# Splitting four value tiles and their attention weights into float32r high and low parts for the attention product

A Trainium2 kernel in raw Bass, reviewed for correctness before it was run.

## The reference

~~~python
import math
import jax, jax.numpy as jnp
from jax import lax
import numpy as np
D_MODEL = 1024
BATCH = 1
SEQ = 128
DEPTH = 1
DEC_BATCH = 1
DEC_SEQ = 2048
PAST_LEN = 128
GRID_W = 64
D_MIX = D_MODEL
D_ATT = D_MIX // 2
D_CONV = D_MIX - D_ATT
HEAD_DIM = 64
V_DIM = 2 * HEAD_DIM
N_ATT_HEADS = D_ATT // V_DIM
CONV_W = 3
ROPE_FREQS = HEAD_DIM // 4
ROPE_BASE = 10000.0
Q_BLOCK = 128
EPS = 1e-6
SPLITS = (D_ATT, D_ATT, D_ATT, D_ATT, D_CONV, D_CONV, D_CONV, D_CONV)
D_IN = sum(SPLITS)
kernel_name = "hymba_diffattn_shortconv_dit_step"
def _rms(x, w):
    xf = x.astype(jnp.float32)
    y = xf * lax.rsqrt(jnp.mean(xf * xf, axis=-1, keepdims=True) + EPS)
    return (y * w.astype(jnp.float32)).astype(x.dtype)
def _modulation(cvec, w_ada, b_ada):
    m = jax.nn.silu(cvec) @ w_ada + b_ada
    return jnp.split(m, 3, axis=-1)
def _lambda_init(layer):
    return 0.8 - 0.6 * math.exp(-0.3 * layer)
def _axial_rope_tables(n):
    rows = n // GRID_W
    t = jnp.arange(rows * GRID_W)
    row = (t // GRID_W).astype(jnp.float32)
    col = (t % GRID_W).astype(jnp.float32)
    inv = 1.0 / (ROPE_BASE ** (jnp.arange(ROPE_FREQS, dtype=jnp.float32) / ROPE_FREQS))
    ang_r = row[:, None] * inv
    ang_c = col[:, None] * inv
    shp = (1, n, 1, 1, ROPE_FREQS)
    return (jnp.cos(ang_r).reshape(shp), jnp.sin(ang_r).reshape(shp),
            jnp.cos(ang_c).reshape(shp), jnp.sin(ang_c).reshape(shp))
def _rope_half(x, cos, sin):
    x1, x2 = jnp.split(x, 2, axis=-1)
    cos = cos.astype(x.dtype)
    sin = sin.astype(x.dtype)
    return jnp.concatenate([x1 * cos - x2 * sin, x2 * cos + x1 * sin], axis=-1)
def _apply_axial_rope(x, tables):
    cos_r, sin_r, cos_c, sin_c = tables
    xr, xc = jnp.split(x, 2, axis=-1)
    return jnp.concatenate([_rope_half(xr, cos_r, sin_r), _rope_half(xc, cos_c, sin_c)], axis=-1)
def _diff_attention(q, k, v, lam):
    b, nq = q.shape[0], q.shape[1]
    nblk = nq // Q_BLOCK
    qb = q.reshape(b, nblk, Q_BLOCK, N_ATT_HEADS, 2, HEAD_DIM).swapaxes(0, 1)
    scale = HEAD_DIM ** -0.5
    def one(qblk):
        s = jnp.einsum('bqhmd,bkhmd->bhmqk', qblk, k).astype(jnp.float32) * scale
        p = jax.nn.softmax(s, axis=-1)
        a = p[:, :, 0] - lam * p[:, :, 1]
        return jnp.einsum('bhqk,bkhe->bqhe', a.astype(v.dtype), v)
    out = lax.map(one, qb)
    return out.swapaxes(0, 1).reshape(b, nq, N_ATT_HEADS, V_DIM)
def _short_conv(u, w, b):
    up = jnp.pad(u, ((0, 0), (1, 1), (0, 0)))
    return up[:, :-2] * w[0] + up[:, 1:-1] * w[1] + up[:, 2:] * w[2] + b
def _project(x, shift, scale, norm_w, w_in, q_norm_w, k_norm_w):
    b, n = x.shape[0], x.shape[1]
    h = _rms(x, norm_w) * (1 + scale) + shift
    z = h @ w_in
    idx = list(np.cumsum(SPLITS)[:-1])
    q, k, v, g_att, cb, cc, ch, g_conv = jnp.split(z, idx, axis=-1)
    q = _rms(q.reshape(b, n, N_ATT_HEADS, 2, HEAD_DIM), q_norm_w)
    k = _rms(k.reshape(b, n, N_ATT_HEADS, 2, HEAD_DIM), k_norm_w)
    v = v.reshape(b, n, N_ATT_HEADS, V_DIM)
    return q, k, v, g_att, cb, cc, ch, g_conv
def _finish(x, att, g_att, cb, cc, ch, g_conv, gate, subln_w, conv_w, conv_b, w_out, lam_init):
    b, n = x.shape[0], x.shape[1]
    att = _rms(att, subln_w) * (1.0 - lam_init)
    att = att.reshape(b, n, D_ATT) * jax.nn.silu(g_att)
    conv = cb * _short_conv(cc * ch, conv_w, conv_b) * jax.nn.silu(g_conv)
    y = jnp.concatenate([att, conv], axis=-1) @ w_out
    return x + gate * y
def setup_inputs(seed: int = 0) -> dict:
    key = jax.random.key(seed)
    ks = jax.random.split(key, 20)
    f = jnp.float32
    nrm = lambda k, s, sc: jax.random.normal(k, s, f) * sc
    return {
        "x_prompt": nrm(ks[0], (BATCH, SEQ, D_MODEL), 1.0),
        "x_sample": nrm(ks[1], (DEC_BATCH, DEC_SEQ, D_MODEL), 1.0),
        "cache_k": nrm(ks[2], (DEC_BATCH, DEPTH, PAST_LEN, N_ATT_HEADS, 2, HEAD_DIM), 1.0),
        "cache_v": nrm(ks[3], (DEC_BATCH, DEPTH, PAST_LEN, N_ATT_HEADS, V_DIM), 1.0),
        "c": nrm(ks[4], (DEC_BATCH, D_MODEL), 1.0),
        "c_ctx": nrm(ks[5], (D_MODEL,), 1.0),
        "norm_w": 1.0 + nrm(ks[6], (DEPTH, D_MODEL), 0.02),
        "w_ada": nrm(ks[7], (DEPTH, D_MODEL, 3 * D_MODEL), 0.5 * D_MODEL ** -0.5),
        "b_ada": nrm(ks[8], (DEPTH, 3 * D_MODEL), 0.02),
        "w_in": nrm(ks[9], (DEPTH, D_MODEL, D_IN), D_MODEL ** -0.5),
        "q_norm_w": 1.0 + nrm(ks[10], (DEPTH, HEAD_DIM), 0.02),
        "k_norm_w": 1.0 + nrm(ks[11], (DEPTH, HEAD_DIM), 0.02),
        "lambda_q1": nrm(ks[12], (DEPTH, HEAD_DIM), 0.1),
        "lambda_k1": nrm(ks[13], (DEPTH, HEAD_DIM), 0.1),
        "lambda_q2": nrm(ks[14], (DEPTH, HEAD_DIM), 0.1),
        "lambda_k2": nrm(ks[15], (DEPTH, HEAD_DIM), 0.1),
        "subln_w": 1.0 + nrm(ks[16], (DEPTH, V_DIM), 0.02),
        "conv_w": nrm(ks[17], (DEPTH, CONV_W, D_CONV), CONV_W ** -0.5),
        "conv_b": nrm(ks[18], (DEPTH, D_CONV), 0.02),
        "w_out": nrm(ks[19], (DEPTH, D_MIX, D_MODEL), D_MIX ** -0.5),
    }
def reference(x_prompt, x_sample, cache_k, cache_v, c, c_ctx, norm_w, w_ada, b_ada, w_in,
              q_norm_w, k_norm_w, lambda_q1, lambda_k1, lambda_q2, lambda_k2, subln_w,
              conv_w, conv_b, w_out):
    rope = _axial_rope_tables(x_sample.shape[1])
    xp = x_prompt
    xs = x_sample
    new_k = []
    new_v = []
    for i in range(DEPTH):
        lam_init = _lambda_init(i)
        lam = (jnp.exp(jnp.sum(lambda_q1[i].astype(jnp.float32) * lambda_k1[i].astype(jnp.float32)))
               - jnp.exp(jnp.sum(lambda_q2[i].astype(jnp.float32) * lambda_k2[i].astype(jnp.float32)))
               + lam_init)
        sh_c, sc_c, ga_c = _modulation(c_ctx, w_ada[i], b_ada[i])
        q, k, v, g_att, cb, cc, ch, g_conv = _project(xp, sh_c, sc_c, norm_w[i], w_in[i],
                                                      q_norm_w[i], k_norm_w[i])
        new_k.append(k)
        new_v.append(v)
        att = _diff_attention(q, k, v, lam)
        xp = _finish(xp, att, g_att, cb, cc, ch, g_conv, ga_c, subln_w[i], conv_w[i], conv_b[i],
                     w_out[i], lam_init)
        sh, sc, ga = _modulation(c, w_ada[i], b_ada[i])
        q, k, v, g_att, cb, cc, ch, g_conv = _project(xs, sh[:, None], sc[:, None], norm_w[i],
                                                      w_in[i], q_norm_w[i], k_norm_w[i])
        q = _apply_axial_rope(q, rope)
        k = _apply_axial_rope(k, rope)
        k_all = jnp.concatenate([k, cache_k[:, i].astype(k.dtype)], axis=1)
        v_all = jnp.concatenate([v, cache_v[:, i].astype(v.dtype)], axis=1)
        att = _diff_attention(q, k_all, v_all, lam)
        xs = _finish(xs, att, g_att, cb, cc, ch, g_conv, ga[:, None], subln_w[i], conv_w[i],
                     conv_b[i], w_out[i], lam_init)
    new_cache_k = jnp.stack(new_k, axis=1)
    new_cache_v = jnp.stack(new_v, axis=1)
    return (xp, xs, new_cache_k, new_cache_v)
_drawn_inputs = setup_inputs
def setup_inputs(seed=0):
    import zlib
    import numpy as np
    out = dict(_drawn_inputs(seed))
    spreads = {}
    factors = {'cache_k': 8.0,
     'cache_v': 8.0,
     'norm_w': 2.843,
     'q_norm_w': 8.0,
     'k_norm_w': 2.739,
     'lambda_q1': 8.0,
     'lambda_k1': 4.597,
     'lambda_q2': 64.0,
     'lambda_k2': 8.0,
     'subln_w': 64.0,
     'conv_b': 26.682}
    for name, (base, spread) in spreads.items():
        noise = np.random.default_rng([zlib.crc32(name.encode()), seed]).standard_normal(out[name].shape)
        drawn = base * np.exp(spread * noise) if base else spread * noise
        out[name] = __import__('jax').numpy.asarray(drawn.astype(out[name].dtype))
    for name, factor in factors.items():
        out[name] = (out[name] * factor).astype(out[name].dtype)
    return out
~~~

## The kernel before

This version passed the check below.

Parts that the change does not touch are left out, as marked.

~~~python
import math
from contextlib import ExitStack
import numpy as np
import concourse.bass as bass
from concourse import mybir
F32 = mybir.dt.float32
F32R = mybir.dt.float32r
ALU = mybir.AluOpType
ACT = mybir.ActivationFunctionType
AX = mybir.AxisListType
P = 128
D = 1024
DJ = D // P
SAMPLE, PROMPT, CACHE = 2048, 128, 128
T = SAMPLE + PROMPT
KEYS = SAMPLE + CACHE
KCOLS = KEYS + PROMPT
H = 4
HD = 64
N = 512
NG = -(-T // N)
GW = -(-T // (NG * 64)) * 64
GROUPS = [(g * GW, min(GW, T - g * GW)) for g in range(NG)]
TG = NG - 1
SPLIT = SAMPLE - GROUPS[TG][0]
XG = 256
XGROUPS = [(g * XG, XG) for g in range(SAMPLE // XG)] + [(SAMPLE, PROMPT)]
XN = len(XGROUPS)
ADA = [(0, 4), (4, 8), (8, 12), (12, 14), (14, 16)]
KT = KEYS // P
TILES = T // P
EPS = 1e-6
LAM_INIT = 0.8 - 0.6 * math.exp(-0.3 * 0)
BANKS = 5
QK_UNITS = 2 * NG
CV = 5
CV_UNITS = CV * NG
QT = SAMPLE // P
NORM_AT = {2: 0, 4: 1, 5: 2, 6: 3}
ITS = H * QT // 4
TGROUPS = [(0, 4), (4, 4), (8, 4), (12, 4), (16, 1)]
PIECES = [(0, 1024), (1024, 1792), (1792, KEYS)]
WIDE = [512, 384, 384]
PARTS = [(1, 1024, 1408), (1, 1408, 1792), (2, 1792, KEYS)]
S_COMB, S_TR, S_PV, S_OUT = 1, 2, 4, 5
GATE_ROWS = [(v, o) for v in range(2) for o in range(-1, DJ)]
GATE_CUT = [0, 6, 12, 18, 18]
NT = H * QT
WO0 = 5
def wait(eng, sem, value):
    if isinstance(value, int) and value <= 0:
        return
    eng.wait_ge(sem, value)
def hymba_layer(nc, a):
    spill = {}
    for name, shape in (("k", [H, 2, P, KCOLS]), ("q", [H, 2, P, T]), ("v", [H, P, TILES, P]),
                        ("ga", [H, P, T]), ("cv", [H, 2, P, T]), ("att", [H, P, T])):
        spill[name] = nc.dram_tensor(f"spill_{name}", shape, F32, kind="Internal").ap()
    ctx = ExitStack()
    with ctx:
        def sb(name, shape, dt=F32, c=ctx):
            return c.enter_context(nc.sbuf_tensor(name, shape, dt))
        def sem(name):
            return ctx.enter_context(nc.semaphore(name))
        ps = ctx.enter_context(nc.psum_tensor("ps", [P, 8, N], F32))
        cst = sb("cst", [P, 3, P])
        ident, ones, blk = cst[:, 0], cst[:, 1], cst[:, 2]
        small = sb("small", [P, 67])
        norm_w, qk_w, subln = small[:, 0:8], small[:, 8:10], small[:, 10:11]
# ... lines 70 to 79 left out
        lamc = sb("lamc", [P, 2])
        sublns = sb("sublns", [P, 1])
        qks = sb("qks", [P, 2])
        tick = sb("tick", [P, 1])
        stt = sb("stt", [P, 2, 8, 6])
        with ExitStack() as ectx:
            sc = sb("sc", [P, DJ, 32], F32, ectx)
            lamv = sb("lamv", [P, 4, HD], F32, ectx)
            lamj = sb("lamj", [P, 2, HD], F32, ectx)
        with ExitStack() as ectx:
            qsl = sb("qsl", [P, 2, GW], F32R, ectx)
            blkr = sb("blkr", [P, P], F32R, ectx)
        cb = sb("cb", [P, D])
        cw = sb("cw", [P, 4])
        with ExitStack() as actx:
            with ExitStack() as mctx:
                wad = sb("wad", [P, 16, DJ, P], F32, mctx)
                raw2 = sb("raw2", [P, 2, DJ, P], F32, mctx)
                modr = sb("modr", [P, 16 * P], F32, mctx)
                craw = sb("craw", [P, H * P], F32, mctx)
            hT = sb("hT", [P, 2, DJ, T], F32R, actx)
            with ExitStack() as qctx:
                sb("pad2", [P, 2, 2, DJ, P], F32, qctx)
                qx = sb("qx", [P, 8, N], F32, qctx)
                xt1 = sb("xt1", [P, 2, D], F32, qctx)
# ... lines 105 to 118 left out
            ep = sb("ep", [P, 2 * H * P], F32, uctx)
            stp = sb("stp", [P, 4, 2 * H], F32, uctx)
            sb("upad3", [P, 2 * T - 2 * H * P - 8 * H + 2 * P], F32, uctx)
            vp = sb("vp", [P, H, P], F32, uctx)
        with ExitStack() as bctx:
            kb = sb("kb", [P, 2, 2, KEYS], F32R, bctx)
            qb = sb("qb", [P, 4, 2, 2, P], F32R, bctx)
            sb("epad", [P, P], F32, bctx)
            e1 = sb("e1", [P, 2, KEYS], F32, bctx)
            e0 = sb("e0", [P, 4, KEYS], F32, bctx)
            with ExitStack() as kctx:
                kp = sb("kp", [P, H, T], F32R, kctx)
            at = sb("at", [P, 2, KT, 2 * P], F32, bctx)
            vb = sb("vb", [P, KT, P], F32, bctx)
            atto = sb("atto", [P, 2, 2 * P], F32, bctx)
            sb("spad", [P, 12 * 8 + 8 * H], F32, bctx)
            worw = sb("worw", [P, 2, DJ, P], F32, bctx)
            with ExitStack() as pctx:
                sb("vpad", [P, 6 * H * P], F32, pctx)
                sb("qpad", [P, 9 * H * P - P], F32, pctx)
                qp = sb("qp", [P, 2, 2 * H, P], F32R, pctx)
            wo = sb("wo", [P, DJ, 2, DJ, P], F32R, bctx)
        with ExitStack() as cctx:
            atr = sb("atr", [P, H, N], F32, cctx)
            csr = sb("csr", [P, 4, N], F32, cctx)
            sb("pad0", [P, 2 * KEYS - 8 * N], F32, cctx)
            mixc0 = sb("mixc0", [P, 2, H, N], F32R, cctx)
            gar = sb("gar", [P, H, N], F32, cctx)
            sb("pad1", [P, 2 * KEYS + 17 * P - 12 * N], F32, cctx)
            cy = sb("cy", [P, 2, N], F32, cctx)
            with ExitStack() as rctx:
                cr2a = sb("cr2a", [P, 2, N], F32, rctx)
            csh = sb("csh", [P, 2, N], F32R, cctx)
            sb("pad2a", [P, KEYS - 4 * N], F32, cctx)
            yo = sb("yo", [P, 4, N], F32, cctx)
# ... lines 154 to 272 left out
        den_done = sem("den_done")
        rden_done = sem("rden_done")
        rl_done = sem("rl_done")
        coef_done = sem("coef_done")
        e1_done = sem("e1_done")
        e1a_done = sem("e1a_done")
        e0_done = sem("e0_done")
        a_ready = sem("a_ready")
        a1_ready = sem("a1_ready")
        t_mm = sem("t_mm")
        t_act = sem("t_act")
        t_dve = sem("t_dve")
        pv_mm = sem("pv_mm")
        att_evac = sem("att_evac")
        att_stored = [sem(f"att_stored{i}") for i in range(2)]
        c_raw = [sem(f"c_raw{i}") for i in range(2)]
        c_whi = sem("c_whi")
        c_wlo = sem("c_wlo")
        c_at = sem("c_at")
        c_ga = sem("c_ga")
        c_mix = [sem(f"c_mix{i}") for i in range(2)]
        c_x = [sem(f"c_x{i}") for i in range(2)]
        c_sq = sem("c_sq")
        c_sqh = sem("c_sqh")
        c_sql = sem("c_sql")
# ... lines 298 to 312 left out
        V_UNITS = TILES
        QK0 = V_UNITS
        CV0 = V_UNITS + H * QK_UNITS
        ALL = CV0 + H * CV_UNITS
        CHUNKS = 32
        QKC, CVC = 4, 12
        CV_SLOT = [4, 1, 0, 2, 3]
        CV_RAW = [0, 1, 0, 1, 0]
# ... lines 321 to 324 left out
        def v_tiles(g):
            return range(max(0, 2 * g - 3), 2 * g - 1) if g < XN else range(2 * g - 3, TILES)
        def trbank(g):
            cnt = TGROUPS[g][1]
            return ps[:, 5 + g % 2, 0:cnt * P] if g < 4 else ps[:, 4, 3 * P:(3 + cnt) * P]
        def early_pair(c):
            k0, k1 = PIECES[c]
            both = ps[:, 5:7, :].rearrange("p c n -> p (c n)")
            return both[:, N - WIDE[c]:N - WIDE[c] + k1 - k0]
        def early_third(m):
            return ps[:, (7, 4)[m], 0:WIDE[2]]
        def pair(c):
# ... lines 337 to 340 left out
        def _(sp):
# ... lines 342 to 372 left out
            for hl, src in ((0, vhi), (1, vlo)):
                sp.dma_start(spill["k"][:, hl, :, T:KCOLS].rearrange("h p t -> p h t"),
                             src.rearrange("p (h t) -> p h t", h=H)).then_inc(stored, 16)
            sp.wait_ge(mod_cp, len(ADA))
            sp.wait_ge(mod_tr, len(ADA))
            sp.wait_ge(w_lo, 4)
            for g in range(1, XN + 1):
# ... lines 380 to 385 left out
                if 2 <= g <= 3:
                    load_w(g + 2, g % 2)
                if g == 8:
                    sp.wait_ge(w_lo, 5)
                    load_w(6, 0)
                if g == XN:
                    sp.wait_ge(hlo_ready, XN)
                    sp.dma_start(scr[:, 0:2 * T], a["rope"]).then_inc(s_rope, 16)
                for t in v_tiles(g):
                    sp.wait_ge(z_used, t + 1)
                    sp.dma_start(spill["v"][:, :, t, :].rearrange("h p e -> p h e"),
                                 vout[t % 2].rearrange("p (h e) -> p h e", h=H)).then_inc(v_stored[t % 2], 16)
            sp.dma_start(a["new_v"], vout[(TILES - 1) % 2]).then_inc(aux_stored, 16)
            for h in range(H):
                for u in range(QK_UNITS):
                    c0, n = GROUPS[u % NG]
                    if u == 2:
                        sp.wait_ge(w_lo, 6 + 2 * h)
                        load_w(7 + 2 * h, 1)
                    if u == (7 if h < H - 1 else 5):
                        sp.wait_ge(w_lo, 7 + 2 * h)
                        load_w(8 + 2 * h, 0)
                    if h == H - 1 and u == 6:
                        sp.wait_ge(w_lo, CVC + 2)
                        load_w(CVC + 3, 1)
# ... lines 411 to 418 left out
                    for hl, src in ((0, qhi), (1, qlo)):
                        sp.dma_start(dst[h, hl, :, c0:c0 + n], src[u % 2][:, 0:n]).then_inc(q_stored[u % 2], 16)
            def load_q(t, head, col):
                for ver in range(2):
                    for hl in range(2):
                        half = HD * (hl ^ ver)
                        sp.dma_start(f32(qb[half:half + HD, t, ver]),
                                     spill["q"][head, hl, :, col:col + P].rearrange("(m d) t -> d m t", m=2))\
                            .then_inc(s_q[t], 16)
            def load_k(head):
                for hl in range(2):
                    for k0, k1, c0 in ((0, SAMPLE, 0), (SAMPLE, KEYS, T)):
                        sp.dma_start(f32(kb[HD * hl:HD * hl + HD, head % 2, :, k0:k1]),
                                     spill["k"][head, hl, :, c0:c0 + k1 - k0].rearrange("(m d) t -> d m t", m=2))\
                            .then_inc(s_k, 16)
            def load_v(head, part):
                j0, j1 = (0, 9) if part == 0 else (9, KT - 1)
                sp.dma_start(vb[:, j0:j1], spill["v"][head, :, j0:j1]).then_inc(s_v[part], 16)
                if part == 1:
                    sp.dma_start(vb[:, KT - 1], a["cache_v"][:, head * P:(head + 1) * P]).then_inc(s_v[part], 16)
            def load_prompt():
                for head in range(H):
                    for hl in range(2):
                        for ver in range(2):
                            half = HD * (hl ^ ver)
                            sp.dma_start(f32(qp[half:half + HD, ver, 2 * head:2 * head + 2]),
                                         spill["q"][head, hl, :, SAMPLE:T].rearrange("(m d) t -> d m t", m=2))\
                                .then_inc(s_p, 16)
                        sp.dma_start(f32(kp[HD * hl:HD * hl + HD, head, 0:2 * P].rearrange("p (m t) -> p m t", m=2)),
                                     spill["k"][head, hl, :, SAMPLE:T].rearrange("(m d) t -> d m t", m=2))\
                            .then_inc(s_p, 16)
            def load_prompt_v():
                sp.dma_start(vp[:], spill["v"][:, :, TILES - 1].rearrange("h p e -> p h e")).then_inc(s_vp, 16)
            def load_gate(i):
                f = next(f for f in range(H) if i < GATE_CUT[f + 1])
                if i - GATE_CUT[f] < 2:
                    sp.wait_ge(w_lo, CVC + CV * (f + 1))
                else:
                    sp.wait_ge(g_done, i - 1)
                v, o = GATE_ROWS[i]
                src = a["c_rows"][:, v] if o < 0 else a["w_gate"][o]
                sp.dma_start(raw[:, i % 2].rearrange("p j t -> p (j t)"), src).then_inc(s_gate[i % 2], 16)
            def store_conv(f, tg):
                c0, c1 = behind(tg)
                sp.wait_ge(cvc, 4 + 6 * (NG * f + tg) + 6)
                for hl, src in ((0, chi), (1, clo)):
                    sp.dma_start(spill["cv"][f, hl, :, c0:c1], src[:, 0:c1 - c0]).then_inc(stored, 16)
            def first_keys(k0, k1, c0, done):
                for hl in range(2):
                    sp.dma_start(f32(kb[HD * hl:HD * hl + HD, 0, :, k0:k1]),
                                 spill["k"][0, hl, :, c0:c0 + k1 - k0].rearrange("(m d) t -> d m t", m=2)).then_inc(done, 16)
            for f in range(H):
                c = CVC + CV * f
                for tg in range(NG):
# ... lines 473 to 479 left out
                    if tg < 3:
                        for i in range(GATE_CUT[f] + 2 * tg, min(GATE_CUT[f] + 2 * tg + 2, GATE_CUT[f + 1])):
                            load_gate(i)
                    sp.wait_ge(z_used, CV0 + CV_UNITS * f + CV * tg + 1)
                    sp.dma_start(spill["ga"][f, :, c0:c0 + n], gs[:, 0:n]).then_inc(aux_stored, 16)
                    if tg == 3 and f + 1 < H:
                        sp.wait_ge(g_done, GATE_CUT[f + 1])
# ... lines 487 to 536 left out
            def load_mix(tg):
# ... lines 538 to 540 left out
                for hl in range(2):
                    sp.dma_start(f32(mixc[par][:, hl, :, 0:n]),
                                 spill["cv"][:, hl, :, c0:c0 + n].rearrange("f p t -> p f t")).then_inc(c_mix[par], 16)
            def load_x(tg):
                c0, n = GROUPS[tg]
# ... lines 546 to 548 left out
            for it in range(ITS):
                head = it // 4
                for t in range(4):
                    n = 4 * it + t
                    sp.wait_ge(s_pair, 4 * (n + 1))
                    if n == 0:
                        sp.wait_ge(s_ctx, 2)
                    if it % 4 == 0 and t == 0 and head + 1 < H:
                        load_k(head + 1)
                    if it % 4 == 0 and head > 0 and t == 2:
                        sp.wait_ge(pv_mm, 4 * it - 1)
                        load_v(head, 0)
                    if it % 4 == 0 and head > 0 and t == 3:
                        sp.wait_ge(pv_mm, 4 * it)
                        load_v(head, 1)
                    if it + 1 < ITS:
# ... lines 565 to 570 left out
            load_gates(0)
            sp.wait_ge(t_mm, 5 * NT)
            load_x(0)
            load_att(1)
            load_gates(1)
            sp.wait_ge(pv_mm, NT)
            sp.wait_ge(c_wlo, DJ)
            sp.wait_ge(p_stored, 16)
# ... lines 579 to 586 left out
                    load_x(tg + 1)
                c0, n = GROUPS[tg]
                for o in range(DJ):
                    sp.wait_ge(o_used, DJ * tg + o + 1)
                    sp.dma_start(a["y"][o, :, c0:c0 + n], yo[:, o % 4, 0:n]).then_inc(o_st[o % 4], 16)
            for i in range(4):
                sp.wait_ge(o_st[i], 16 * 2 * NG)
        @block.gpsimd
        def _(pool):
            pool.memset(sc[:], 0.0).then_inc(sc_zero, 1)
            pool.memset(eps[:], EPS).then_inc(zr_ready, 1)
            pool.memset(lamc[:, 0:1], 1.0).then_inc(p_t1, 1)
            pool.wait_ge(s_rope, 16)
            def qk_unit(h, u, unit=True, lo=True):
                k = QK_UNITS * h + u
                b = u % 2
                if unit:
                    n = GROUPS[u % NG][1]
                    t1, t2 = qt1[b][:, 0:n], qt2[b][:, 0:n]
                    cols = slice(GROUPS[u % NG][0], GROUPS[u % NG][0] + n)
                    if u == NG + 1:
                        pool.wait_ge(aux_stored, 16 * (h + 2))
                    pool.wait_ge(z_used, QK0 + k + 1)
                    wait(pool, q_hi, k - 1)
                    wait(pool, q_lo, k - 1)
                    pool.tensor_tensor(t1, qzn[b][:, 0:n], cosT[:, cols], ALU.mult).then_inc(p_t1, 1)
                    pool.wait_ge(sh_ready, k + 1)
                    pool.tensor_tensor(t2, t2, sinT[:, cols], ALU.mult).then_inc(p_t2, 1)
                    pool.wait_ge(p_t1, 1 + k + 1)
                    pool.wait_ge(p_t2, k + 1)
                    pool.tensor_tensor(t1, t1, t2, ALU.add).then_inc(zr_ready, 1)
                if lo:
                    n = GROUPS[(u - 1) % NG][1]
                    pool.wait_ge(q_hi, k)
                    if u > 2 or not isinstance(h, int) or h > 0:
                        pool.wait_ge(q_stored[1 - b], 32 * (5 * h + (u - 3) // 2 + 1))
                    pool.tensor_tensor(r32(qlo[1 - b][:, 0:n]), qt1[1 - b][:, 0:n], qhi[1 - b][:, 0:n], ALU.subtract)\
                        .then_inc(q_lo, 1)
# ... lines 625 to 634 left out
            def factors(n, t):
                b = t % 2
                pool.wait_ge(rden_done, n + 1)
                pool.tensor_tensor(stt[:, b, 6, 2:4], stt[:, b, 6, 0:2], lamc[:, :], ALU.mult).then_inc(rl_done, 1)
                pool.wait_ge(rl_done, n + 1)
                pool.tensor_tensor(three(stt[:, b, 7, :]), three(stt[:, b, 3, :]), bc(stt[:, b, 6, 2:4]), ALU.mult)\
                    .then_inc(coef_done, 1)
                pool.wait_ge(coef_done, n + 1)
                for c, k0, k1 in PARTS:
                    pool.tensor_tensor(e1[:, b, k0:k1], e1[:, b, k0:k1],
# ... lines 645 to 649 left out
                for i, (k0, k1) in enumerate(((1024, 1600), (1600, KEYS))):
                    pool.wait_ge(e1_done, 3 * n + 2 + i)
                    pool.wait_ge(e0_done, 3 * n + 2 + i)
                    add = pool.tensor_tensor(e0[:, t, k0:k1], e0[:, t, k0:k1], e1[:, b, k0:k1], ALU.add)
                add.then_inc(a1_ready, 1)
            for t in range(4):
                factors(t, t)
# ... lines 657 to 660 left out
        def _(pe):
# ... lines 662 to 771 left out
            with pe.Fori(1, H - 1) as f:
                for i in range(CV_UNITS):
                    conv_unit(f, i // CV, i % CV)
            def scores(it, t, out, m, c):
                k0, k1 = PIECES[c]
                for ver in range(2):
# ... lines 778 to 782 left out
                return mm
            def early_scores(p):
                if p == 0:
                    pe.wait_ge(s_q[0], 64)
                    pe.wait_ge(s_k0, 32 * (NG - 1))
                    pe.wait_ge(pr_v, 2)
                wait(pe, exp_done, p)
                scores(0, 0, early_pair(p % 2), p // 2, p % 2).then_inc(s_pair, 1)
            def early_thirds(m):
                if m == 0:
                    pe.wait_ge(s_k1, 64)
                    pe.wait_ge(pr_a, 3)
                else:
                    pe.wait_ge(z_used, ALL - 2)
                for ver in range(2):
                    mm = pe.matmul(early_third(m), qb[:, 0, ver, m], kb[:, 1, m, 0:WIDE[2]], start=(ver == 0), stop=(ver == 1))
                mm.then_inc(s_ctx, 1)
            for i in range(CV_UNITS):
                conv_unit(H - 1, i // CV, i % CV)
# ... lines 802 to 813 left out
            def transposes(n, t, g):
                j0, cnt = TGROUPS[g]
                if isinstance(n, int) and n == 0 and g == 0:
                    pe.wait_ge(pr_v, 2)
                if g == 0:
                    pe.wait_ge(a_ready, n + 1)
                if g == 2:
                    pe.wait_ge(a1_ready, n + 1)
                if g == 1:
                    wait(pe, t_dve, n)
                else:
                    wait(pe, t_act, {0: 4 * n - 1, 2: 4 * n + 1, 3: 4 * n + 2, 4: 4 * n}[g])
                for i in range(cnt):
                    mm = pe.transpose(trbank(g)[:, i * P:(i + 1) * P], e0[:, t, (j0 + i) * P:(j0 + i + 1) * P], ident)
                mm.then_inc(t_mm, 1)
            def product(b, half, part):
                js = (range(0, 9), range(9, KT))[half]
                cut = (0, 2, 4, 6, 9) if half == 0 else (0, 2, 4, 6, 8)
                for i in range(cut[part], cut[part + 1]):
                    mm = pe.matmul(ps[:, 7, b * 2 * P:(b + 1) * 2 * P], vb[:, js[i]], at[:, b, js[i], :],
                                   start=(half == 0 and i == 0), stop=(half == 1 and i == len(js) - 1))
                if part == 3:
                    mm.then_inc(pv_mm, 1)
            def step(it, t, sc=True, tr=True, tr_last=True, pv=True):
                n = 4 * it + t
                for p in range(4):
                    if sc:
                        if p == 0:
                            pe.wait_ge(s_q[t], 64 * (it + 1))
                            if t == 0:
                                pe.wait_ge(s_k, 64 + 64 * (it // 4))
                        if not (isinstance(n, int) and n == 1 and p < 2):
                            pe.wait_ge(exp_done, 4 * n + p - 1)
                        scores(it, t, pair(p % 2), p // 2, p % 2).then_inc(s_pair, 1)
                    if sc and p == 1:
                        if isinstance(n, int) and n == 1:
                            pe.wait_ge(s_k, 64)
                        wait(pe, expc_done, 2 * n)
                        wait(pe, t_act, 4 * (n - S_TR))
                        scores(it, t, ps[:, 4, 0:WIDE[2]], 0, 2).then_inc(s_ctx, 1)
                    if p == 0 and tr_last:
                        if sc or n == NT:
                            pe.wait_ge(expc_done, 2 * n)
                        transposes(n - 1 - S_TR, (t - 1 - S_TR) % 4, 4)
                    if pv:
                        half = t % 2
                        b = t // 2
                        if p == 0:
                            pe.wait_ge(s_v[half], (32 if half else 16) * ((it + 3) // 4))
                            if half == 0:
                                pe.wait_ge(t_act, 4 * (n - 3) + 3)
                                wait(pe, att_evac, 2 * it - (2 if t == 0 else 1))
                            else:
                                pe.wait_ge(t_act, 4 * (n - 3))
                                pe.wait_ge(t_dve, n - 3)
                        product(b, half, p)
                    if tr:
                        transposes(n - S_TR, (t - S_TR) % 4, p)
                    if sc and p == 2:
                        pe.wait_ge(expc_done, 2 * n + 1)
                        scores(it, t, ps[:, 4, 0:WIDE[2]], 1, 2).then_inc(s_ctx, 1)
            pe.wait_ge(z_used, ALL)
            for it in range(2):
                for t in range(0 if it else 1, 4):
                    n = 4 * it + t
                    if n == S_PV:
                        pe.wait_ge(pr_a, 3)
                    step(it, t, tr=n >= S_TR, tr_last=n > S_TR, pv=n >= S_PV)
            with pe.Fori(2, ITS) as it:
                for t in range(4):
                    step(it, t)
            def csums(k, n):
# ... lines 886 to 891 left out
                if k < H:
                    pe.wait_ge(exp_done, 4 * NT)
                    bank = k
                else:
                    bank = 6 + k % 2
                    if k == H:
                        pe.wait_ge(t_dve, NT)
                    elif k == H + 1:
                        pe.wait_ge(att_evac, NT // 2)
# ... lines 901 to 904 left out
                else:
                    pe.matmul(ps[:, bank, 0:n], onesr[:], csh[:, k % 2, 0:n], start=True, stop=False)
                    pe.matmul(ps[:, bank, 0:n], onesr[:], csl[:, k % 2, 0:n], start=False, stop=True).then_inc(c_sum, 1)
            def out_half(tg, o, half):
                n = GROUPS[tg][1]
                k = DJ * tg + o
# ... lines 911 to 927 left out
                if half:
                    mm.then_inc(o_mm, 1)
            step(ITS, 0, sc=False)
            for h in range(H):
# ... lines 932 to 946 left out
        def _(act):
            act.wait_ge(s_const, 48)
            act.wait_ge(sc_zero, 1)
            act.activation(sc[:, :, 0:2], c_in.rearrange("p (j v) -> p j v", v=2), ACT.Silu).then_inc(sc_ready, 1)
            act.wait_ge(lam_ch, 2)
            act.activation(lamt[:, 2:4], lamt[:, 0:2], ACT.Exp).then_inc(lam_e, 1)
            def w_split(c, buf, slot, ordinal):
                act.wait_ge(s_raw[buf], 16 * ordinal)
                act.activation(w[:, slot, 0], raw[:, buf], ACT.Copy).then_inc(w_hi, 1)
            def v_hi(t):
                act.wait_ge(z_mm, t + 1)
                if t < 2:
                    act.wait_ge(stored, 32)
                else:
                    act.wait_ge(v_stored[t % 2], 16 * (t // 2))
                act.activation(vout[t % 2], ps[:, t % BANKS, :], ACT.Copy).then_inc(z_used, 1)
            def x_square(g):
                if g == 0:
                    act.wait_ge(s_x[0], 16)
                    act.activation(xt[0], xbuf(0).rearrange("p j t -> p (j t)").rearrange("p (i d) -> p i d", i=2),
                                   ACT.Square).then_inc(sq_ready, 1)
                    return
                act.wait_ge(s_xt[g % 2], 16 * ((g + 1) // 2))
                for i in range(XGROUPS[g][1] // P):
                    sq = act.activation(xt[g % 2][:, i], xt[g % 2][:, i], ACT.Square, accum_out=xss[:, g, i:i + 1])
                sq.then_inc(sq_ready, 1)
            def mod_copy(i):
                n0, n1 = ADA[i]
# ... lines 975 to 1265 left out
        def _(dve):
# ... lines 1267 to 1315 left out
            for c in range(2):
                w_split(c, c, c)
            dve.wait_ge(mod_tr, len(ADA))
            dve.tensor_tensor(mod[:, 0:16], ps[:, 7, 0:32].rearrange("p (n v) -> p n v", v=2),
                              b_ada[:, 0:16].rearrange("p (n o) -> p n o", o=1).to_broadcast([P, 16, 2]), ALU.add)\
# ... lines 1321 to 1344 left out
                    .then_inc(hlo_ready, 1)
                if g == 0:
                    cache_lo(0)
                if g < 2:
                    x_recip(g + 1)
                if g + 1 < XN:
                    normalize(g + 1)
                if 1 <= g < XN - 2:
                    x_recip(g + 2)
                if g == 6:
                    w_split(4, 0, 4)
            dve.wait_ge(lam_ch, 7)
            dve.tensor_copy(blkr[:], blk).then_inc(blk_ready, 1)
            def square_lo(k, u):
                n = GROUPS[u % NG][1]
                dve.wait_ge(sq_hi, k + 1)
                dve.wait_ge(sq_all, k + 1)
                wait(dve, sum_mm, XN + k - 1)
                dve.tensor_tensor(qsl[:, u % 2, 0:n], qsq[:, 0:n], f32(qsh[:, u % 2, 0:n]), ALU.subtract)\
                    .then_inc(sq_lo, 1)
            def qk_unit(h, u, ahead=True):
                n = GROUPS[u % NG][1]
                comp = 1 - u // NG
                k = QK_UNITS * h + u
                b = u % 2
# ... lines 1370 to 1373 left out
                half = ps[:, 5 + (XN + u) % 2, 0:n]
                dve.scalar_tensor_tensor(half, half, HD * EPS, qr2[b][:, 0:n], ALU.add, ALU.mult).then_inc(half_vr2, 1)
                dve.wait_ge(half_vr2, k + 1)
                dve.scalar_tensor_tensor(rs, half, -1.5, rs, ALU.add, ALU.mult).then_inc(rstd_ready, 1)
                dve.wait_ge(rstd_ready, XN + k + 1)
                wait(dve, p_t1, k)
                wait(dve, sh_ready, k - 1)
                dve.scalar_tensor_tensor(zn, ps[:, (QK0 + u) % BANKS, 0:n], qks[:, comp:comp + 1], rs,
                                         ALU.mult, ALU.mult).then_inc(z_used, 1)
                wait(dve, zr_ready, k)
                dve.wait_ge(z_used, QK0 + k + 1)
                dve.tensor_copy(tick[:], eps[:])
                dve.stream_shuffle(qt2[b][:, 0:n], zn, [i ^ 16 for i in range(32)]).then_inc(sh_ready, 1)
# ... lines 1387 to 1500 left out
            def conv(f, last):
# ... lines 1502 to 1505 left out
                for tg in range(NG):
# ... lines 1507 to 1516 left out
                    g = gcb[:, c0:c0 + n]
                    dve.tensor_tensor(g, z[1], sig[:, 1, 0:n], ALU.mult).then_inc(z_used, 1)
                    if last and tg == TG:
                        early_max(0)
                    dve.wait_ge(z_mm, z0 + 3)
                    dve.wait_ge(z_used, z0 + 2)
                    dve.tensor_tensor(g, z[2], g, ALU.mult).then_inc(z_used, 1)
                    if last and tg == TG - 1:
                        prompt_den()
# ... lines 1526 to 1533 left out
                    dve.wait_ge(z_mm, z0 + 4)
                    dve.tensor_copy(ccs[:, 0:n], z[3]).then_inc(z_used, 1)
                    if last and tg == TG:
                        early_max(2)
                    dve.wait_ge(z_mm, z0 + 5)
                    dve.wait_ge(z_used, z0 + 4)
                    for seq, o, cols in useq(tg):
                        um = dve.tensor_tensor(seq[:, o + 1:o + 1 + cols.stop - cols.start], z[4][:, cols], ccs[:, cols],
                                               ALU.mult)
                    um.then_inc(z_used, 1)
                    if last and tg == TG:
                        early_max(3)
                        early_max_third(1)
                        both_maxima(0, 0)
                    if tg == TG and not last:
                        w_split(CVC + CV * f + CV + 1, 1, CV_SLOT[1])
                    dve.wait_ge(z_used, z0 + 5)
                    if tg == 0:
                        dve.wait_ge(tapped, f + 1)
# ... lines 1553 to 1559 left out
                                          b_ada[:, 16:24].rearrange("p (n o) -> p n o", o=1).to_broadcast([P, DJ, 2]),
                                          ALU.add).then_inc(mod_ch, 1)
            for f in range(H):
                conv(f, f == H - 1)
            dve.wait_ge(mod_ch, 4)
            def wo_lo(n):
                dve.wait_ge(c_whi, n + 1)
                dve.tensor_tensor(wo[:, n, 1], worw[:, n % 2], f32(wo[:, n, 0]), ALU.subtract).then_inc(c_wlo, 1)
            def tr_dve(n, t):
                j0, cnt = TGROUPS[3]
                dve.wait_ge(t_mm, 5 * n + 4)
                if t % 2 == 0:
                    wait(dve, pv_mm, n - 2)
                dve.tensor_copy(at[:, t // 2, j0:j0 + cnt, (t % 2) * P:(t % 2 + 1) * P],
                                trbank(3).rearrange("p (j q) -> p j q", j=cnt)).then_inc(t_dve, 1)
            def combine(n, t):
                k0, k1 = PIECES[0]
                dve.wait_ge(e1a_done, n + 1)
                dve.scalar_tensor_tensor(e0[:, t, k0:k1], e0[:, t, k0:k1], stt[:, t % 2, 7, 0:1],
                                         e1[:, t % 2, k0:k1], ALU.mult, ALU.add).then_inc(a_ready, 1)
            def bc(x):
                return x.rearrange("p (m o) -> p m o", o=1).to_broadcast([P, 2, 3])
            def three(x):
                return x.rearrange("p (m c) -> p m c", m=2)
            def max_third(n, t, m):
                dve.wait_ge(s_ctx, 2 * n + 1 + m)
                dve.tensor_reduce(stt[:, t % 2, 0, 3 * m + 2:3 * m + 3], ps[:, 4, 0:WIDE[2]], AX.X, ALU.max,
                                  negate=True).then_inc(mxc_done, 1)
            def step(it, t, sc=True, den=True, comb=True, tr_last=True):
                n = 4 * it + t
                b = t % 2
                for p in range(4):
# ... lines 1592 to 1594 left out
                    if sc:
                        dve.wait_ge(s_pair, 4 * n + p + 1)
                        if p == 0:
                            wait(dve, coef_done, n - 1)
# ... lines 1599 to 1731 left out
def kernel(**inputs):
# ... lines 1733 to 1746 left out
    small = np.concatenate([
        cols(x["norm_w"][0]), np.tile(x["q_norm_w"][0], 2)[:, None], np.tile(x["k_norm_w"][0], 2)[:, None],
# ... lines 1749 to 1771 left out
    aps = {k[3:]: nc.dram_tensor(k, v.shape, mybir.dt.from_np(v.dtype), kind="ExternalInput").ap()
           for k, v in arrays.items()}
    for name, shape in (("y", [DJ, P, T]), ("new_k", [H, P, PROMPT]), ("new_v", [P, H * P])):
        aps[name] = nc.dram_tensor(f"out_{name}", shape, F32, kind="ExternalOutput").ap()
# ... lines 1776 to 1783 left out
~~~

## The change

The product of attention weights and V runs in plain fp32. For key tiles 12 to 15 the change replaces each fp32 matmul with three float32r matmuls: high by high, high by low and low by high. GpSimd splits V into `vhl` while V is produced, and the parts go through a new DRAM spill `vs`. The Vector engine splits the transposed weights into `ath` and `atl` as it evacuates PSUM, and the tile order and waits are rearranged to suit.

~~~diff
--- before.py
+++ after.py
@@ -38,8 +38,11 @@
 QT = SAMPLE // P
 NORM_AT = {2: 0, 4: 1, 5: 2, 6: 3}
 ITS = H * QT // 4
 TGROUPS = [(0, 4), (4, 4), (8, 4), (12, 4), (16, 1)]
+SB0, SB = TGROUPS[3]
+HALVES = ([0, 1, 2, 3, 12, 4, 13, 14, 15], [5, 6, 7, 8, 9, 10, 11, 16])
+CUTS = ((0, 2, 4, 6, 9), (0, 2, 4, 6, 8))
 PIECES = [(0, 1024), (1024, 1792), (1792, KEYS)]
 WIDE = [512, 384, 384]
 PARTS = [(1, 1024, 1408), (1, 1408, 1792), (2, 1792, KEYS)]
 S_COMB, S_TR, S_PV, S_OUT = 1, 2, 4, 5
@@ -53,9 +56,9 @@
     eng.wait_ge(sem, value)
 def hymba_layer(nc, a):
     spill = {}
     for name, shape in (("k", [H, 2, P, KCOLS]), ("q", [H, 2, P, T]), ("v", [H, P, TILES, P]),
-                        ("ga", [H, P, T]), ("cv", [H, 2, P, T]), ("att", [H, P, T])):
+                        ("vs", [2, H, P, SB, P]), ("ga", [H, P, T]), ("cv", [H, 2, P, T]), ("att", [H, P, T])):
         spill[name] = nc.dram_tensor(f"spill_{name}", shape, F32, kind="Internal").ap()
     ctx = ExitStack()
     with ctx:
         def sb(name, shape, dt=F32, c=ctx):
@@ -88,8 +91,10 @@
             lamj = sb("lamj", [P, 2, HD], F32, ectx)
         with ExitStack() as ectx:
             qsl = sb("qsl", [P, 2, GW], F32R, ectx)
             blkr = sb("blkr", [P, P], F32R, ectx)
+        with ExitStack() as vctx:
+            vhl = sb("vhl", [P, 2, SB, P], F32R, vctx)
         cb = sb("cb", [P, D])
         cw = sb("cw", [P, 4])
         with ExitStack() as actx:
             with ExitStack() as mctx:
@@ -127,8 +132,10 @@
             e1 = sb("e1", [P, 2, KEYS], F32, bctx)
             e0 = sb("e0", [P, 4, KEYS], F32, bctx)
             with ExitStack() as kctx:
                 kp = sb("kp", [P, H, T], F32R, kctx)
+            with ExitStack() as hctx:
+                ath = sb("ath", [P, 2, KT, 2 * P], F32R, hctx)
             at = sb("at", [P, 2, KT, 2 * P], F32, bctx)
             vb = sb("vb", [P, KT, P], F32, bctx)
             atto = sb("atto", [P, 2, 2 * P], F32, bctx)
             sb("spad", [P, 12 * 8 + 8 * H], F32, bctx)
@@ -137,8 +144,9 @@
                 sb("vpad", [P, 6 * H * P], F32, pctx)
                 sb("qpad", [P, 9 * H * P - P], F32, pctx)
                 qp = sb("qp", [P, 2, 2 * H, P], F32R, pctx)
             wo = sb("wo", [P, DJ, 2, DJ, P], F32R, bctx)
+            atl = sb("atl", [P, SB, 2 * P], F32R, bctx)
         with ExitStack() as cctx:
             atr = sb("atr", [P, H, N], F32, cctx)
             csr = sb("csr", [P, 4, N], F32, cctx)
             sb("pad0", [P, 2 * KEYS - 8 * N], F32, cctx)
@@ -281,8 +289,12 @@
         a1_ready = sem("a1_ready")
         t_mm = sem("t_mm")
         t_act = sem("t_act")
         t_dve = sem("t_dve")
+        t_dvh = sem("t_dvh")
+        vs_hi = sem("vs_hi")
+        vs_lo = sem("vs_lo")
+        vs_stored = sem("vs_stored")
         pv_mm = sem("pv_mm")
         att_evac = sem("att_evac")
         att_stored = [sem(f"att_stored{i}") for i in range(2)]
         c_raw = [sem(f"c_raw{i}") for i in range(2)]
@@ -394,8 +406,13 @@
                 for t in v_tiles(g):
                     sp.wait_ge(z_used, t + 1)
                     sp.dma_start(spill["v"][:, :, t, :].rearrange("h p e -> p h e"),
                                  vout[t % 2].rearrange("p (h e) -> p h e", h=H)).then_inc(v_stored[t % 2], 16)
+                    if SB0 <= t < SB0 + SB:
+                        sp.wait_ge(vs_lo, t - SB0 + 1)
+                        for hl in range(2):
+                            sp.dma_start(spill["vs"][hl, :, :, t - SB0].rearrange("h p e -> p h e"), f32(vhl[:, hl]))\
+                                .then_inc(vs_stored, 16)
             sp.dma_start(a["new_v"], vout[(TILES - 1) % 2]).then_inc(aux_stored, 16)
             for h in range(H):
                 for u in range(QK_UNITS):
                     c0, n = GROUPS[u % NG]
@@ -431,12 +448,15 @@
                         sp.dma_start(f32(kb[HD * hl:HD * hl + HD, head % 2, :, k0:k1]),
                                      spill["k"][head, hl, :, c0:c0 + k1 - k0].rearrange("(m d) t -> d m t", m=2))\
                             .then_inc(s_k, 16)
             def load_v(head, part):
-                j0, j1 = (0, 9) if part == 0 else (9, KT - 1)
-                sp.dma_start(vb[:, j0:j1], spill["v"][head, :, j0:j1]).then_inc(s_v[part], 16)
-                if part == 1:
-                    sp.dma_start(vb[:, KT - 1], a["cache_v"][:, head * P:(head + 1) * P]).then_inc(s_v[part], 16)
+                if part == 0:
+                    sp.dma_start(vb[:, 0:5], spill["v"][head, :, 0:5]).then_inc(s_v[0], 16)
+                    for hl in range(2):
+                        sp.dma_start(f32(vhl[:, hl]), spill["vs"][hl, head]).then_inc(s_v[0], 16)
+                else:
+                    sp.dma_start(vb[:, 5:SB0], spill["v"][head, :, 5:SB0]).then_inc(s_v[1], 16)
+                    sp.dma_start(vb[:, KT - 1], a["cache_v"][:, head * P:(head + 1) * P]).then_inc(s_v[1], 16)
             def load_prompt():
                 for head in range(H):
                     for hl in range(2):
                         for ver in range(2):
@@ -595,8 +615,15 @@
         def _(pool):
             pool.memset(sc[:], 0.0).then_inc(sc_zero, 1)
             pool.memset(eps[:], EPS).then_inc(zr_ready, 1)
             pool.memset(lamc[:, 0:1], 1.0).then_inc(p_t1, 1)
+            for t in range(SB0, SB0 + SB):
+                rows = vout[t % 2].rearrange("p (j e) -> p j e", j=SB)
+                pool.wait_ge(z_used, t + 1)
+                wait(pool, vs_stored, 32 * (t - SB0))
+                pool.tensor_copy(vhl[:, 0], rows).then_inc(vs_hi, 1)
+                pool.wait_ge(vs_hi, t - SB0 + 1)
+                pool.tensor_tensor(vhl[:, 1], rows, f32(vhl[:, 0]), ALU.subtract).then_inc(vs_lo, 1)
             pool.wait_ge(s_rope, 16)
             def qk_unit(h, u, unit=True, lo=True):
                 k = QK_UNITS * h + u
                 b = u % 2
@@ -826,8 +853,75 @@
                 for i in range(cnt):
                     mm = pe.transpose(trbank(g)[:, i * P:(i + 1) * P], e0[:, t, (j0 + i) * P:(j0 + i + 1) * P], ident)
                 mm.then_inc(t_mm, 1)
             def product(b, half, part):
+                js, cut = HALVES[half], CUTS[half]
+                out = ps[:, 7, b * 2 * P:(b + 1) * 2 * P]
+                for i in range(cut[part], cut[part + 1]):
+                    j, first, last = js[i], half == 0 and i == 0, half == 1 and i == len(js) - 1
+                    if SB0 <= j < SB0 + SB:
+                        pe.matmul(out, vhl[:, 0, j - SB0], ath[:, b, j], start=first, stop=False)
+                        pe.matmul(out, vhl[:, 0, j - SB0], atl[:, j - SB0], start=False, stop=False)
+                        mm = pe.matmul(out, vhl[:, 1, j - SB0], ath[:, b, j], start=False, stop=last)
+                    else:
+                        mm = pe.matmul(out, vb[:, j], at[:, b, j, :], start=first, stop=last)
+                if part == 3:
+                    mm.then_inc(pv_mm, 1)
+            def scores(it, t, out, m, c):
+                k0, k1 = PIECES[c]
+                for ver in range(2):
+                    for c0 in range(k0, k1, WIDE[c]):
+                        c1 = c0 + WIDE[c]
+                        keys = kb[:, 0, m, c0:c1] if isinstance(it, int) else \
+                            kb[:, bass.ds((it // 4) % 2, 1), m, c0:c1].rearrange("p o t -> p (o t)")
+                        mm = pe.matmul(out[:, c0 - k0:c1 - k0], qb[:, t, ver, m], keys, start=(ver == 0), stop=(ver == 1))
+                return mm
+            def early_scores(p):
+                if p == 0:
+                    pe.wait_ge(s_q[0], 64)
+                    pe.wait_ge(s_k0, 32 * (NG - 1))
+                    pe.wait_ge(pr_v, 2)
+                wait(pe, exp_done, p)
+                scores(0, 0, early_pair(p % 2), p // 2, p % 2).then_inc(s_pair, 1)
+            def early_thirds(m):
+                if m == 0:
+                    pe.wait_ge(s_k1, 64)
+                    pe.wait_ge(pr_a, 3)
+                else:
+                    pe.wait_ge(z_used, ALL - 2)
+                for ver in range(2):
+                    mm = pe.matmul(early_third(m), qb[:, 0, ver, m], kb[:, 1, m, 0:WIDE[2]], start=(ver == 0), stop=(ver == 1))
+                mm.then_inc(s_ctx, 1)
+            for i in range(CV_UNITS):
+                conv_unit(H - 1, i // CV, i % CV)
+                if i == CV * (TG - 1):
+                    prompt_scores()
+                if i == CV * (TG - 1) + 3:
+                    prompt_transposes()
+                if i == CV * (TG - 1) + 4:
+                    prompt_product()
+                if i > CV * TG:
+                    early_scores(i - CV * TG - 1)
+                if i == CV * TG + 2:
+                    early_thirds(0)
+                if i == CV * TG + 4:
+                    early_thirds(1)
+            def transposes(n, t, g):
+                j0, cnt = TGROUPS[g]
+                if isinstance(n, int) and n == 0 and g == 0:
+                    pe.wait_ge(pr_v, 2)
+                if g == 0:
+                    pe.wait_ge(a_ready, n + 1)
+                if g == 2:
+                    pe.wait_ge(a1_ready, n + 1)
+                if g == 1:
+                    wait(pe, t_dve, n)
+                else:
+                    wait(pe, t_act, {0: 4 * n - 1, 2: 4 * n + 1, 3: 4 * n + 2, 4: 4 * n}[g])
+                for i in range(cnt):
+                    mm = pe.transpose(trbank(g)[:, i * P:(i + 1) * P], e0[:, t, (j0 + i) * P:(j0 + i + 1) * P], ident)
+                mm.then_inc(t_mm, 1)
+            def product(b, half, part):
                 js = (range(0, 9), range(9, KT))[half]
                 cut = (0, 2, 4, 6, 9) if half == 0 else (0, 2, 4, 6, 8)
                 for i in range(cut[part], cut[part + 1]):
                     mm = pe.matmul(ps[:, 7, b * 2 * P:(b + 1) * 2 * P], vb[:, js[i]], at[:, b, js[i], :],
@@ -858,15 +952,16 @@
                     if pv:
                         half = t % 2
                         b = t // 2
                         if p == 0:
-                            pe.wait_ge(s_v[half], (32 if half else 16) * ((it + 3) // 4))
+                            pe.wait_ge(s_v[half], (32 if half else 48) * ((it + 3) // 4))
                             if half == 0:
                                 pe.wait_ge(t_act, 4 * (n - 3) + 3)
                                 wait(pe, att_evac, 2 * it - (2 if t == 0 else 1))
                             else:
                                 pe.wait_ge(t_act, 4 * (n - 3))
-                                pe.wait_ge(t_dve, n - 3)
+                        if p == 2 and half == 0:
+                            pe.wait_ge(t_dve, n - 2)
                         product(b, half, p)
                     if tr:
                         transposes(n - S_TR, (t - S_TR) % 4, p)
                     if sc and p == 2:
@@ -958,8 +1053,10 @@
                 if t < 2:
                     act.wait_ge(stored, 32)
                 else:
                     act.wait_ge(v_stored[t % 2], 16 * (t // 2))
+                if SB0 <= t - 2 < SB0 + SB:
+                    act.wait_ge(vs_lo, t - 2 - SB0 + 1)
                 act.activation(vout[t % 2], ps[:, t % BANKS, :], ACT.Copy).then_inc(z_used, 1)
             def x_square(g):
                 if g == 0:
                     act.wait_ge(s_x[0], 16)
@@ -1353,8 +1450,9 @@
                     x_recip(g + 2)
                 if g == 6:
                     w_split(4, 0, 4)
             dve.wait_ge(lam_ch, 7)
+            dve.wait_ge(vs_stored, 32 * SB)
             dve.tensor_copy(blkr[:], blk).then_inc(blk_ready, 1)
             def square_lo(k, u):
                 n = GROUPS[u % NG][1]
                 dve.wait_ge(sq_hi, k + 1)
@@ -1568,11 +1666,14 @@
             def tr_dve(n, t):
                 j0, cnt = TGROUPS[3]
                 dve.wait_ge(t_mm, 5 * n + 4)
                 if t % 2 == 0:
-                    wait(dve, pv_mm, n - 2)
-                dve.tensor_copy(at[:, t // 2, j0:j0 + cnt, (t % 2) * P:(t % 2 + 1) * P],
-                                trbank(3).rearrange("p (j q) -> p j q", j=cnt)).then_inc(t_dve, 1)
+                    wait(dve, pv_mm, n - 1)
+                cols = slice((t % 2) * P, (t % 2 + 1) * P)
+                src = trbank(3).rearrange("p (j q) -> p j q", j=cnt)
+                dve.tensor_copy(ath[:, t // 2, j0:j0 + cnt, cols], src).then_inc(t_dvh, 1)
+                dve.wait_ge(t_dvh, n + 1)
+                dve.tensor_tensor(atl[:, :, cols], src, f32(ath[:, t // 2, j0:j0 + cnt, cols]), ALU.subtract).then_inc(t_dve, 1)
             def combine(n, t):
                 k0, k1 = PIECES[0]
                 dve.wait_ge(e1a_done, n + 1)
                 dve.scalar_tensor_tensor(e0[:, t, k0:k1], e0[:, t, k0:k1], stt[:, t % 2, 7, 0:1],
~~~

## The check

The check is the build for the chip, then a run in the instruction-level simulator with its race detector on. The run must end, and the outputs must be finite and agree with the reference within bounds. The ways it can end:

A. it passes
B. a data race: two accesses to the same memory (SBUF, PSUM or DRAM) that nothing orders, a PSUM bank conflict among them
C. a semaphore race: a wait that different increments can meet, or an increment or clear that is not ordered with a wait and can change what the wait sees
D. deadlock or hang: instructions wait on each other for ever, whether the build finds the cycle, the simulator stops, or the run times out
E. NaN or inf turns up in an output or on the way
F. wrong values: finite, but they differ from the reference by more than the check allows
G. a read of memory that was never written or still holds another tile's data, or an access out of bounds
H. the build refuses the kernel: no space, an operand or instruction that the hardware rules do not allow, or a check of the builder such as low-precision accumulation
I. the chip stops the program with an error

## The review, before the run

**Least trusted place: the PE stream around `def product`.** The hunk there goes from 8 lines to 75. It holds more than a new `product`. It repeats `scores`, `early_scores` and `early_thirds`, then the executed loop `for i in range(CV_UNITS): conv_unit(H - 1, i // CV, i % CV)`, then `transposes`. The old `def product` follows as unchanged context. Two things result.

1. The new `product` is rebound before `step` calls it. The old one runs and reads `vb[:, 12..15]`, which `load_v` no longer fills. It also reads only the high half of the weights, since `at` shares its address with `ath`. The attention output would be wrong.

2. The last conv block is issued twice, with its prompt and early-score matmuls. This happens earlier in time.

**Second pass in numbers.** NG = 5, CV_UNITS = 25, CV0 = 17 + 40 = 57 and ALL = 157. Head 3's units are 132 to 156, on bank `unit % 5`. All semaphores here only count up, so the waits of pass two have already been met. The PE does not stall. The highest `z_used` it has waited for is ALL − 2 = 155, and the highest `exp_done` is 3.

- Bank 4: `early_thirds(1)` has just written `ps[:, 4, 0:384]` for `early_max_third(1)` on DVE. Unit 134 (134 % 5 = 4) then writes bank 4 again. Nothing makes the PE wait for that read.
- Banks 0 and 1: units 135 and 136 overwrite the results of 155 and 156. Their DVE readers (`ccs` from `z[3]`, then `z[4]`) give `z_used` 156 and 157, and the PE waits for neither.
- Banks 5 and 6: the second `early_scores(1)` overwrites `early_pair(1)` after waiting only for `exp_done >= 1`. The fourth early exp may still be reading it.
- SBUF: `hT` and the `bctx` buffers share addresses. `kb` starts where `hT` starts. `vb` lies at offset 32640 = 15·2176, which is `hT[:, 1, 7]`. `e1[:, 0]` is `hT[:, 0, 5]`. Pass two reads all of `hT` again while exps and Q, K and V loads are overwriting it. Those writers were released by pass one's counters.

As the Trainium skill's PSUM page says, engines must be kept apart per bank and quadrant. Here the only guards are stale counts. The extra `s_pair` and `s_ctx` increments also release later consumers early. These come from one in-order engine, so the unordered memory accesses are the first symptom. Every repeated wait is already satisfied, so a hang is unlikely.

**Checked and found sound**
- V split: Pool waits `z_used >= t + 1` and `vs_stored >= 32*(t - SB0)`. ACT waits `vs_lo` before reusing `vout`. SP stores after `vs_lo`.
- `vhl` shares its address with `qsl`/`blkr` and `cb`. `dve.wait_ge(vs_stored, 32 * SB)` stands before `blkr` is written. The gate rows end at f = 2 with a `g_done` wait, so `cb` should be free before `load_v(0, 0)`.
- The `spill["vs"]` read after write is ordered through DVE's `vs_stored` wait and later `z_used` increments.
- `s_v[0]` gets three DMAs per head, matching 48. `s_v[1]` gets two, matching 32.
- `HALVES` covers 0 to 16 once. Both halves' cuts match their lengths, 9 and 8.
- `tr_dve` orders its two writes by `t_dvh`. `pv_mm >= n - 1` would protect the single `atl`.
- Space: `bctx` grows by 1024 words to 54912 of 57344 per partition. About 1600 visible words come before it, so it probably fits.
- Stale `vb` tiles hold old finite `hT` data, so NaN is not expected first.

Chances: A 1%, B 88%, C 3%, D 2%, E 1%, F 2%, G 1%, H 2%, I 0%.

Forecast: B

## The result

The version read memory that it had not written, or went out of bounds.

~~~text
RuntimeError: Attempt to read data for sbuf tensor hT (id: 33) accessed memory that's potentially conflicting with
  - kb (line 65, 
~~~

## The repair

A later version passed the same check. Against the failing version:

~~~diff
--- before.py
+++ after.py
@@ -858,80 +858,18 @@
                 out = ps[:, 7, b * 2 * P:(b + 1) * 2 * P]
                 for i in range(cut[part], cut[part + 1]):
                     j, first, last = js[i], half == 0 and i == 0, half == 1 and i == len(js) - 1
                     if SB0 <= j < SB0 + SB:
                         pe.matmul(out, vhl[:, 0, j - SB0], ath[:, b, j], start=first, stop=False)
                         pe.matmul(out, vhl[:, 0, j - SB0], atl[:, j - SB0], start=False, stop=False)
                         mm = pe.matmul(out, vhl[:, 1, j - SB0], ath[:, b, j], start=False, stop=last)
                     else:
                         mm = pe.matmul(out, vb[:, j], at[:, b, j, :], start=first, stop=last)
-                if part == 3:
-                    mm.then_inc(pv_mm, 1)
-            def scores(it, t, out, m, c):
-                k0, k1 = PIECES[c]
-                for ver in range(2):
-                    for c0 in range(k0, k1, WIDE[c]):
-                        c1 = c0 + WIDE[c]
-                        keys = kb[:, 0, m, c0:c1] if isinstance(it, int) else \
-                            kb[:, bass.ds((it // 4) % 2, 1), m, c0:c1].rearrange("p o t -> p (o t)")
-                        mm = pe.matmul(out[:, c0 - k0:c1 - k0], qb[:, t, ver, m], keys, start=(ver == 0), stop=(ver == 1))
-                return mm
-            def early_scores(p):
-                if p == 0:
-                    pe.wait_ge(s_q[0], 64)
-                    pe.wait_ge(s_k0, 32 * (NG - 1))
-                    pe.wait_ge(pr_v, 2)
-                wait(pe, exp_done, p)
-                scores(0, 0, early_pair(p % 2), p // 2, p % 2).then_inc(s_pair, 1)
-            def early_thirds(m):
-                if m == 0:
-                    pe.wait_ge(s_k1, 64)
-                    pe.wait_ge(pr_a, 3)
-                else:
-                    pe.wait_ge(z_used, ALL - 2)
-                for ver in range(2):
-                    mm = pe.matmul(early_third(m), qb[:, 0, ver, m], kb[:, 1, m, 0:WIDE[2]], start=(ver == 0), stop=(ver == 1))
-                mm.then_inc(s_ctx, 1)
-            for i in range(CV_UNITS):
-                conv_unit(H - 1, i // CV, i % CV)
-                if i == CV * (TG - 1):
-                    prompt_scores()
-                if i == CV * (TG - 1) + 3:
-                    prompt_transposes()
-                if i == CV * (TG - 1) + 4:
-                    prompt_product()
-                if i > CV * TG:
-                    early_scores(i - CV * TG - 1)
-                if i == CV * TG + 2:
-                    early_thirds(0)
-                if i == CV * TG + 4:
-                    early_thirds(1)
-            def transposes(n, t, g):
-                j0, cnt = TGROUPS[g]
-                if isinstance(n, int) and n == 0 and g == 0:
-                    pe.wait_ge(pr_v, 2)
-                if g == 0:
-                    pe.wait_ge(a_ready, n + 1)
-                if g == 2:
-                    pe.wait_ge(a1_ready, n + 1)
-                if g == 1:
-                    wait(pe, t_dve, n)
-                else:
-                    wait(pe, t_act, {0: 4 * n - 1, 2: 4 * n + 1, 3: 4 * n + 2, 4: 4 * n}[g])
-                for i in range(cnt):
-                    mm = pe.transpose(trbank(g)[:, i * P:(i + 1) * P], e0[:, t, (j0 + i) * P:(j0 + i + 1) * P], ident)
-                mm.then_inc(t_mm, 1)
-            def product(b, half, part):
-                js = (range(0, 9), range(9, KT))[half]
-                cut = (0, 2, 4, 6, 9) if half == 0 else (0, 2, 4, 6, 8)
-                for i in range(cut[part], cut[part + 1]):
-                    mm = pe.matmul(ps[:, 7, b * 2 * P:(b + 1) * 2 * P], vb[:, js[i]], at[:, b, js[i], :],
-                                   start=(half == 0 and i == 0), stop=(half == 1 and i == len(js) - 1))
                 if part == 3:
                     mm.then_inc(pv_mm, 1)
             def step(it, t, sc=True, tr=True, tr_last=True, pv=True):
                 n = 4 * it + t
                 for p in range(4):
                     if sc:
                         if p == 0:
                             pe.wait_ge(s_q[t], 64 * (it + 1))
                             if t == 0:
~~~

## Why

**The fault.** The hunk at `def product` puts a second copy of a stretch of the PE program after the new `product`. Most of that copy is function definitions, which issue nothing. This part does issue instructions:

`for i in range(CV_UNITS):`
`conv_unit(H - 1, i // CV, i % CV)`

It carries the calls to `prompt_scores`, `early_scores` and the rest. The same loop already stands earlier in the PE program, so the last head's 25 conv units are issued twice.

**How the message comes about.** `hT` opens in `actx` and `kb` in `bctx`. The two contexts follow each other at the same indentation, so `kb` takes the bytes where `hT` began.

`hT` holds 2·8·2176 = 34816 words per partition and `kb` holds 2·2·2176 = 8704. `kb` therefore covers `hT[:, 0, 0:4]`, and `kb[:, 0, m]` covers `hT[:, 0, m]` column for column.

With NG = 5 and GW = 448, the groups start at columns 0, 448, 896, 1344 and 1792. In the first pass the sharing needs each group's keys to land only in columns that the conv units have finished with. The wait `pe.wait_ge(s_k0, 32 * (NG - 1))` fits that: four groups of two DMAs give 128. It stands in `early_scores(0)`, called at i = 21, when only columns from 1792 up are still needed from `hT`.

The second pass starts again at i = 0, which is group 0, columns 0 to 447. The PE has already waited for `s_k0` to reach 128 and has used those bytes as keys. The read of `hT` now meets bytes that belong to `kb`, and the simulator refuses it.

That wait also fits the result G. The load of head 0's keys into columns 0 to 1791 of `kb[:, 0]` is ordered before the second read, so for these bytes there is no race. The data is simply no longer `hT`.

**The repair.** It deletes the whole copy. The line that removes the message is the repeated `for i in range(CV_UNITS):` loop with its calls. Without it, no conv unit goes back to columns of `hT` that the keys have already taken. This cures the fault; it does not silence the check.

Removing the second `def product` has nothing to do with this message, but the change needs it. That definition rebound `product` before `step` used it. It would have read `vb[:, 12]` to `vb[:, 15]`, which `load_v` no longer loads, and would have left out the `atl` products. The run stopped before that point.

The repeated `scores`, `early_scores`, `early_thirds` and `transposes` do no harm as definitions; where the originals are printed, they match. The first `if part == 3:` pair in the deletion is only how the diff aligns, since an equal pair remains after it.

The split itself (`vhl`, `ath`, `atl`, `vs`, `HALVES` and their waits) is untouched by the repair, and the later version passed with it.

**Not settled.** The message is cut after `kb (line 65,`, so it may have named more tensors. It does not name the instruction or the slice of `hT`. The body of `conv_unit` and the remaining key loads are left out. Whether the PSUM races listed in the review would also have been reported is not run.

## On a chip

By the code it would do harm, though this was not run on a chip: the second pass would multiply keys as if they were `hT`, could overwrite PSUM results not yet read, and would raise `s_pair` and `s_ctx` early, while the rebound `product` would give wrong attention. Where the extra matmuls meet another engine in one bank and quadrant, the Trainium skill's PSUM page says the run completes with a collision error and that colliding reads mostly return wrong data.

## The review in hindsight

The review named the cause, the repeated conv loop and the overlap of `hT` with `kb`, but forecast B and gave G 1%.

The step that went wrong is "Pass two reads all of `hT` again while exps and Q, K and V loads are overwriting it." It assumed that all the overwriting was still in flight. For head 0's keys the code shows otherwise: pass one's `early_scores(0)` contains `pe.wait_ge(s_k0, 32 * (NG - 1))`, so the PE itself had waited for `kb[:, 0]`, columns 0 to 1791 by the group sizes, before pass two began. An ordered overwrite followed by a read under the old name is a read of another tensor's data.

The order of symptoms was also open to counting. The review's first PSUM clash is at unit 134, the third unit of pass two. Its unit 132 already reads `hT` columns 0 to 447. The stale read comes before that clash on the PE, yet the review concluded that "the unordered memory accesses are the first symptom."

The line that old `vb` bytes are finite has the same gap. It asks only whether the values are finite, not whether `vb` may read bytes that were last written as `hT`.

## What to carry to other kernels

When a diff hunk is far larger than the function it changes, look in it for statements that execute between the definitions, and for a later definition of the same name that wins. If work is issued again after a buffer's bytes have passed to another tensor, ask of each read whether its engine has already waited for the new owner's write. If it has, expect a read of another tensor's data rather than a race, and place the suspects in program order to see which comes first.
